# A change to a kernel

A Trainium2 kernel in raw Bass. Each change is traced through the code before it is run; then its result is given, and at the end why.

## The inputs

From the reference program:

~~~python
D_MODEL = 1024
BATCH = 1
SEQ = 512
DEPTH = 2
DEC_BATCH = 1
DEC_SEQ = 32
PAST_LEN = 512
CHUNK = 64
Q_BLOCK = 128
HEAD_DIM = 64
FOX_HEADS = 8
DIFF_HEADS = 4
RWKV_HEADS = 8
FOX_W = FOX_HEADS * HEAD_DIM
DIFF_W = DIFF_HEADS * 2 * HEAD_DIM
RWKV_W = RWKV_HEADS * HEAD_DIM
BRANCH_W = 512
N_BRANCH = 3
DECAY_LORA = 64
AAA_LORA = 64
GATE_LORA = 128
RWKV_IN = 3 * RWKV_W + DECAY_LORA + AAA_LORA + GATE_LORA
ROT_DIM = HEAD_DIM // 4
ROPE_THETA = 500000.0
N_MEM = 256
XATTN_HEADS = 4
XATTN_HEAD_DIM = 128
XATTN_W = XATTN_HEADS * XATTN_HEAD_DIM
FFN_HIDDEN = -(-8 * D_MODEL // (3 * 256)) * 256
IN_SPLITS = (FOX_W, FOX_W, FOX_W, FOX_HEADS, DIFF_W, DIFF_W, DIFF_W, RWKV_IN, N_BRANCH * D_MODEL)
IN_WIDTH = sum(IN_SPLITS)
RWKV_SPLITS = (RWKV_W, RWKV_W, RWKV_W, DECAY_LORA, AAA_LORA, GATE_LORA)
FORGET_BIAS_MEAN = 2.0
RMS_EPS = 1e-6
RWKV_GN_EPS = 64e-5
kernel_name = 'hybrid_fox_diff_rwkv7_stream_step'
~~~

The reference program's inputs, by name, type and shape:

~~~text
x_prompt: float32 [1, 512, 1024]
x_sample: float32 [1, 32, 1024]
mem_prompt: float32 [1, 256, 1024]
cache_fox_k: float32 [2, 1, 512, 8, 64]
cache_fox_v: float32 [2, 1, 512, 8, 64]
cache_fox_logf: float32 [2, 1, 512, 8]
cache_diff_k: float32 [2, 1, 512, 4, 2, 64]
cache_diff_v: float32 [2, 1, 512, 4, 128]
state_rwkv: float32 [2, 1, 8, 64, 64]
state_rwkv_shift: float32 [2, 1, 1792]
cache_mem_k: float32 [2, 1, 256, 4, 128]
cache_mem_v: float32 [2, 1, 256, 4, 128]
norm_mix_pre: float32 [2, 1024]
norm_mix_post: float32 [2, 1024]
w_in: float32 [2, 1024, 7944]
fox_forget_bias: float32 [2, 8]
diff_lambda: float32 [2, 4, 64]
diff_subln: float32 [2, 128]
rwkv_mu: float32 [2, 1792]
rwkv_w0: float32 [2, 512]
rwkv_w2: float32 [2, 64, 512]
rwkv_a0: float32 [2, 512]
rwkv_a2: float32 [2, 64, 512]
rwkv_g2: float32 [2, 128, 512]
rwkv_kk_scale: float32 [2, 512]
rwkv_ka: float32 [2, 512]
rwkv_rk: float32 [2, 8, 64]
rwkv_ln_gain: float32 [2, 512]
rwkv_ln_bias: float32 [2, 512]
w_branch: float32 [2, 3, 512, 1024]
w_out: float32 [2, 1024, 1024]
norm_x_pre: float32 [2, 1024]
norm_x_post: float32 [2, 1024]
norm_mem: float32 [2, 1024]
w_xq: float32 [2, 1024, 512]
w_xkv: float32 [2, 1024, 1024]
w_xo: float32 [2, 512, 1024]
norm_ffn_pre: float32 [2, 1024]
norm_ffn_post: float32 [2, 1024]
w_ffn_in: float32 [2, 1024, 5632]
w_ffn_out: float32 [2, 2816, 1024]
~~~

## The kernel

This version passes the check below. Parts that the changes do not touch are left out, as marked.

~~~python
from contextlib import ExitStack
import math
import numpy as np
import concourse.bass as bass
from concourse import mybir
F32 = mybir.dt.float32
BF16 = mybir.dt.bfloat16
F32R = mybir.dt.float32r
ACT = mybir.ActivationFunctionType
ALU = mybir.AluOpType
AX = mybir.AxisListType
ds = bass.ds
D_MODEL, SEQ, DEPTH, DEC_SEQ, PAST = 1024, 512, 2, 32, 512
CHUNK, HEAD_DIM, FOX_HEADS, DIFF_HEADS, RWKV_HEADS = 64, 64, 8, 4, 8
BRANCH_W, N_MEM, X_HEADS, X_DIM = 512, 256, 4, 128
FFN = -(-8 * D_MODEL // (3 * 256)) * 256
RWKV_IN = 3 * 512 + 64 + 64 + 128
IN_WIDTH = 3 * 512 + FOX_HEADS + 3 * 512 + RWKV_IN + 3 * D_MODEL
ROPE_THETA, RMS_EPS, GN_EPS = 500000.0, 1e-6, 64e-5
P = 128
T = SEQ + DEC_SEQ
HT = T // 2
KM = D_MODEL // P
TP = 9 * CHUNK
KF = FFN // P
RING = 4
FFO_SPLIT = (8, 7, 7)
U_IN, U_FORGET, U_MERGE, U_OUT, U_MEM, U_XQ, U_XO, U_FFI, U_FFO = 0, 38, 39, 87, 95, 103, 107, 115, 159
UNITS = U_FFO + 8 * len(FFO_SPLIT)
USES = [(UNITS - p + RING - 1) // RING for p in range(RING)]
V_MERGE, V_OUT, V_FFI, V_FFO = 38, 86, 94, 138
SPLITS = V_FFO + 8 * len(FFO_SPLIT)
X_SPLITS = 4 + 4 + 6 + 4
def unit_of(v):
    return v if v < V_MERGE else v + U_MERGE - V_MERGE if v < V_FFI else v + U_FFI - V_FFI
def depth_of(v):
    if V_MERGE <= v < V_OUT:
        return 8 if (v - V_MERGE) % 4 < 2 else 4
    return FFO_SPLIT[(v - V_FFO) % 3] if v >= V_FFO else 8
N_IN, N_MERGE, N_OUT, N_MEMKV, N_XQ, N_XO, N_FFI, N_FFO = 39, 48, 8, 8, 4, 8, 44, 8
G_IN = 0
G_MERGE = G_IN + N_IN
G_OUT = G_MERGE + N_MERGE
G_MEM = G_OUT + N_OUT
G_XQ = G_MEM + N_MEMKV
G_XO = G_XQ + N_XQ
G_FFI = G_XO + N_XO
G_FFO = G_FFI + N_FFI
TILES = G_FFO + N_FFO
R_FQ, R_FK, R_FV, R_DQ, R_DK, R_DV = (i * 512 for i in range(6))
R_RW = 3072
R_LW = R_RW + RWKV_IN
R_END = R_LW + 3 * 512
# ... lines 54 to 59 left out
NCONST = _n
_v = {}
NVEC_OF = {}
# ... lines 63 to 69 left out
NVEC = _n
FOX_TILES = tuple((0, i) for i in (0, 1, 4, 2, 3)) + tuple((1, i) for i in (0, 1, 2, 4, 3))
DIFF_TILES = (4, 0, 1, 2, 3)
RW_LOADS = 10
def constants():
    c = np.zeros((P, NCONST), np.float32)
    def put(name, a):
        c[:, _c[name][0]:_c[name][1]] = a
    i64 = np.eye(64, dtype=np.float32)
    put("ident", np.eye(P))
    put("stack", np.tile(np.vstack([i64, i64]), (1, 3)))
# ... lines 81 to 92 left out
    for name, m in (("up_d", -1.0 * ((r < s) & same)), ("up_s", r < s), ("up_i", r <= s),
                    ("lo_d", -1.0 * ((r > s) & same)), ("lo_o", (r > s) & ~same)):
        put(name, np.tile(np.vstack([m, m]), (1, 3)))
# ... lines 96 to 98 left out
    half = 8
# ... lines 100 to 108 left out
def build_program(nc, A, C_const, C_rope, O):
    (y_prompt, y_sample, p_fox_k, p_fox_v, p_fox_logf, p_diff_k, p_diff_v, p_state, p_shift, p_mem_k, p_mem_v,
     s_fox_k, s_fox_v, s_fox_logf, s_diff_k, s_diff_v, s_state, s_shift) = O
    proj_d = nc.dram_tensor("proj_scratch", (R_END, T), F32).ap()
    memn_d = nc.dram_tensor("memn_scratch", (P, KM * N_MEM), F32).ap()
    dcum_d = nc.dram_tensor("dcum_scratch", (2, FOX_HEADS, T + PAST), F32).ap()
    with ExitStack() as ctx:
        def sb(name, shape, dt=F32):
            return ctx.enter_context(nc.sbuf_tensor(name, shape, dt))
        def twins(name, shape):
            at = -(-nc.sbuf_base // 32) * 32
            t = sb(name, shape)
            return t, nc.alloc_sbuf_tensor_at(name + "_r", shape, F32R, offset=at)
        def sem(name):
            return ctx.enter_context(nc.semaphore(name))
        xT = sb("xT", [P, KM, T])
        hT, hTR = twins("hT", [P, KM, T])
        ring = sb("ring", [P, RING, 8, P])
        WHI = sb("WHI", [P, 2, 8, P], F32R)
        WLO = sb("WLO", [P, 2, 8, P], F32R)
        brT, brTR = twins("brT", [P, 12, T])
        CB = sb("CB", [P, NCONST])
# ... lines 131 to 134 left out
        VT = sb("VT", [P, P])
# ... lines 136 to 139 left out
        VR = sb("VR", [P, P])
        PLF = sb("PLF", [P, 4, 8])
        NU = 26000
        U, UR = twins("U", [P, NU])
        PS = ctx.enter_context(nc.psum_tensor("PS", [P, 8, 512], F32))
        def const(name):
            return CB[:, _c[name][0]:_c[name][1]]
        def vec(name, i):
            return VT[:, _v[name] + i:_v[name] + i + 1]
        def bank_on(b):
            return PS[:, b:min(b + 2, 8), :].rearrange("p a n -> p (a n)")
        def diff_scores(p, c):
            return pair(c) if DIFF_TILES[p] == 4 else PS[:, 2 * (p % 2) + c, :]
        def pair(q):
            return PS[:, 2 * q:2 * q + 2, :].rearrange("p a n -> p (a n)")
        def carver(start=0):
            at = [start]
            def carve(*dims, of=U):
                n = int(np.prod(dims))
                v = of[:, at[0]:at[0] + n]
                at[0] += n
                assert at[0] <= NU, at[0]
                if len(dims) == 1:
                    return v
                names = " ".join("abc"[:len(dims)])
                return v.rearrange(f"p ({names}) -> p {names}", **{"abc"[i]: d for i, d in enumerate(dims)})
            return carve
        cv = carver(0)
        SQ, RS = cv(KM, T), cv(T)
# ... lines 169 to 171 left out
        cv = carver(KM * T + T)
        EST = cv(2, 2, T)
        AF = cv(T)
        DC = cv(T + PAST)
        LFT = cv(5, 8)
        LFX = cv(T + PAST)
        NDC = cv(T + PAST)
        TZ = cv(2, T)
        ONES = cv(SEQ)
        HH, HL = cv(KM, T, of=UR), cv(KM, T, of=UR)
        cv = carver(0)
        FQ, FK = cv(2, T), cv(2, T + PAST)
        FVR, FPK = cv(2, T), cv(2, 4, HEAD_DIM)
        FVT, FKT = cv(2, 9, HEAD_DIM), cv(2, 5, HEAD_DIM)
        FP, FPT = cv(3, T), cv(2, 5 * P)
        FST = cv(3, 4)
        cv = carver(0)
        ROPE = cv(2, T)
        DQ, DK = cv(2, T), cv(2, T + PAST)
        DVR, DPK = cv(2, T), cv(2, 4, P)
        DVT, DKT = cv(2, 9, P), cv(2, 5, P)
        DPB = cv(3, 2, T)
        DPT = cv(2, 5 * P)
        DTMP, DO, DRS = cv(T), cv(T), cv(T)
        DST = cv(3, 8)
        cv = carver(0)
        LX = cv(2, T + 2)
        LT = cv(2, T + 1)
        LXS = cv(2, T)
        LW2, LG2 = cv(512), cv(512)
        LO = cv(12, T)
        cv = carver(0)
        W_RAW = cv(3, TP)
        Rx, Kx, Vx, LWx, Ax, Gx = (cv(TP) for _ in range(6))
        KR = cv(9, 2 * CHUNK)
        BE, KH = cv(9, CHUNK), cv(9, CHUNK)
        PL = [[cv(3, CHUNK) for _ in range(7)] for _ in range(3)]
        PZA, WWA = cv(2, TP), cv(2, TP)
        PZ, WW = ([a.rearrange("p a b -> p (a b)")[:, g * 384:(g + 1) * 384].rearrange("p (c n) -> p c n", c=3)
                   for g in range(3)] for a in (PZA, WWA))
        DCOL = cv(9)
        XS = cv(2, P)
        GN = KR.rearrange("p a b -> p (a b)")[:, 0:TP]
        BON = Rx
        bd_words = 27 * 3 * P + 12 * P
        BDALL = cv(bd_words)
        BD = [[BDALL[:, (g * 9 + s) * 3 * P:(g * 9 + s + 1) * 3 * P].rearrange("p (c n) -> p c n", c=3)
               for s in range(9)] for g in range(3)]
        BDS = BDALL[:, 27 * 3 * P:].rearrange("p (c n) -> p c n", c=12)
        Yx = Kx
        cv = carver(KM * T + T)
        YT, YL = cv(KM, T), carver(KM * T + T)(KM, T, of=UR)
        SG = cv(4, T)
        TM = cv(2, T)
        HX = cv(KM, T, of=UR)
        BH = cv(12, T, of=UR)
        YH = carver(0)(KM, T, of=UR)
        cv = carver(KM * T + T)
        MNT = cv(KM, N_MEM)
        MKV = cv(2, 2 * 512)
        CKT, CVT = cv(2, 512), cv(2, 512)
        MKT = cv(2, X_HEADS, N_MEM)
        QX = cv(X_HEADS, T)
        OX = cv(X_HEADS, T)
        XP, XPT = cv(3, N_MEM), cv(2, 2 * P)
        XST = cv(3, 4)
        cv = carver(0)
        GH, GL = cv(KF, T, of=UR), cv(KF, T, of=UR)
        HF, SGF = brTR[:, 0:KM, :], brT[:, KM:KM + 4, :]
        cv = carver(0)
        otok = cv(5, D_MODEL)
        consts_loaded, x_loaded, x_put_act, x_put_dve, setup_pe, setup_act, memn_stored = (
            sem(n) for n in ("consts_loaded", "x_loaded", "x_put_act", "x_put_dve", "setup_pe", "setup_act", "memn_stored"))
# ... lines 245 to 247 left out
        split_done, part_used, x_split = sem("split_done"), sem("part_used"), sem("x_split")
        tile_done, tile_freed_act, tile_freed_dve = sem("tile_done"), sem("tile_freed_act"), sem("tile_freed_dve")
# ... lines 250 to 253 left out
        est_stored, est_free = [sem("est_stored0"), sem("est_stored1")], sem("est_free")
# ... lines 255 to 278 left out
        rw_mm, rw_ev, rw_eva = ([sem(f"rw_{n}{g}") for g in range(3)] for n in ("mm", "ev", "eva"))
# ... lines 280 to 285 left out
            sem(n) for n in ("fx_rows", "shift_stored", "memn_loaded", "lo_w_loaded"))
        lam_summed, lf_ready_z, x_updated = sem("lam_summed"), sem("lf_ready_z"), sem("x_updated")
        y_ready, g_ready, x_done = sem("y_ready"), sem("g_ready"), sem("x_done")
        settled = sem("settled")
        NBAR = 10
        def settle(eng):
            eng.sem_inc(settled, 1)
        def phase_end(eng, l, k):
            settle(eng)
            eng.drain().then_inc(bar, 1)
            eng.wait_ge(bar, (l * NBAR + k + 1) * 4)
            settle(eng)
        def half(t, h):
            return t[:, h * HT:(h + 1) * HT]
        def mid(ap, n):
            return ap.rearrange("p (a n) -> p a n", a=1)
        block = ctx.enter_context(nc.Block())
        @block.sync
        def _(sp):
            with sp.Fori(0, DEPTH) as l:
                n = [0]
                last_use = [(split_done, l * SPLITS + 1)] * RING
                def unit(name, row, kn, col, use, width=P, branch=None):
                    pos = n[0] % RING
                    n[0] += 1
                    sp.wait_ge(*last_use[pos])
                    last_use[pos] = use
                    if branch is not None:
                        src = A[name][ds(l, 1), branch:branch + 1].rearrange("l i (k p) n -> p (l i k) n", p=P)
                    else:
                        src = A[name][ds(l, 1)].rearrange("l (k p) n -> p (l k) n", p=P)
                    sp.dma_start(ring[:, pos, 0:kn, 0:width],
                                 src[:, row:row + kn, col:col + width]).then_inc(slot_loaded[pos], 16)
                load = sp.dma_start
                def after_phase(k):
                    sp.wait_ge(bar, (l * NBAR + k + 1) * 4)
# ... lines 322 to 384 left out
                def tiles(g):
                    return tile_done, l * TILES + g
                def split(v):
                    return split_done, l * SPLITS + v + 2
# ... lines 389 to 419 left out
        def _(pe):
# ... lines 421 to 443 left out
            def norm_sums(l, k):
                for h in range(2):
                    for a in range(KM):
                        if h == 0 and a % 2 == 0:
                            pe.wait_ge(sq_act, l * 24 + 4 * k + a // 2 + 1)
                        if h == 0 and a % 2 == 1:
                            pe.wait_ge(sq_dve, l * 24 + 4 * k + a // 2 + 1)
                        ins = mm(half(PS[:, h, :], 0), ones[:, :], half(SQ[:, a, :], h),
                                 start=(a == 0), stop=(a == KM - 1))
                ins.then_inc(sums_done, 1)
            def use_slot(l, n):
                pe.wait_ge(slot_loaded[n % RING], 16 * (l * USES[n % RING] + n // RING + 1))
            def freed(l, g, it=0, per=0):
                pe.wait_ge(tile_freed_act, l * TILES + g + 1 + it * per)
                pe.wait_ge(tile_freed_dve, l * TILES + g + 1 + it * per)
            def dense(l, g, q, n, kn, rhs, width=P):
                use_slot(l, n)
                freed(l, g)
                for k in range(kn):
                    for h in range(2):
                        ins = mm(PS[0:width, 2 * q + h, 0:HT], ring[:, n % RING, k, 0:width], rhs(k, h),
                                 start=(k == 0), stop=(k == kn - 1))
                ins.then_inc(tile_done, 1)
            def dense_split(l, g, q, v, rhs, first=True, last=True, it=0, per=0, per_v=None, need=None):
                pe.wait_ge(split_done, l * SPLITS + v + 2 + it * (per if per_v is None else per_v))
                if first:
                    freed(l, g, it, per)
                kn = depth_of(v)
                for k in range(kn):
                    if need is not None and k % 2 == 0:
                        pe.wait_ge(x_split, l * X_SPLITS + need + k // 2 + 1)
                    whi, wlo = (w[:, v % 2, k, :] for w in (WHI, WLO))
                    xhi, xlo = rhs(k)
                    for n, (w, x) in enumerate(((whi, xhi), (whi, xlo), (wlo, xhi))):
                        for h in range(2):
                            ins = mm(PS[:, 2 * q + h, 0:HT], w, half(x, h), start=(first and k == 0 and n == 0),
                                     stop=(last and k == kn - 1 and n == 2))
                ins.then_inc(tile_done if last else part_used, 1)
            def of_h(k, h):
                return half(hT[:, k, :], h)
            with pe.Fori(0, DEPTH) as l:
                pe.wait_ge(vec_loaded, (l + 1) * 16 * 19)
# ... lines 486 to 488 left out
                phase_end(pe, l, 0)
                def in_tiles(it, j0, n):
                    for j in range(j0, j0 + n):
                        dense_split(l, G_IN + j, j % 4, j, lambda k: (HH[:, k, :], HL[:, k, :]), it=it, per=8,
                                    need=0 if j == 0 else None)
                with pe.Fori(0, 4) as it:
                    in_tiles(it, 0, 8)
                in_tiles(0, 32, 6)
                dense(l, G_IN + 38, 2, U_FORGET, 8, of_h, width=FOX_HEADS)
                pe.wait_ge(tile_freed_act, l * TILES + G_IN + 36 + 5)
                pe.wait_ge(tile_freed_dve, l * TILES + G_IN + 36 + 5)
                pe.wait_ge(plf_loaded, 16 * (l + 1))
                for b in range(4):
# ... lines 502 to 512 left out
                    def put_bank():
                        j = job[0]
                        job[0] += 1
                        pe.wait_ge(fx_put, g * 16 + j + 1)
                        settle(pe)
                        return PS[:, 4 + j % 2, :]
# ... lines 519 to 703 left out
                    def sums(src):
                        for s in range(2):
                            ins = mm(PS[:, 6 + s, 0:hp], const("bdones"), src[:, s * hp:(s + 1) * hp], start=True,
                                     stop=True)
                        return ins
# ... lines 709 to 712 left out
                    def three(gr, bank, at, step, pairs):
                        for c in range(3):
                            for n, (w, x) in enumerate(pairs):
                                x_c = x(c)
                                ins = mm(PS[:, bank, at + step * c:at + step * c + x_c.shape[-1]], w(c), x_c,
                                         start=(n == 0), stop=(n == len(pairs) - 1))
                        return ins
# ... lines 720 to 796 left out
                def of_branch(i):
                    return lambda k: (BH[:, 4 * i + k, :], brTR[:, 4 * i + k, :])
# ... lines 799 to 840 left out
                def x_scores(k):
                    h, i = divmod(k, 5)
                    if k >= 3:
                        pe.wait_ge(xa_exp, l * 20 + k - 2)
                    b, m = k % 3, (P if i < 4 else DEC_SEQ)
                    mm(PS[0:m, b, 0:N_MEM], QX[:, h, i * P:i * P + m], MKT[:, i // 4, h, :], start=True,
                       stop=True).then_inc(xa_scores, 1)
                def x_turn(k):
                    pe.wait_ge(xa_norm, l * 20 + k + 1)
                    pe.wait_ge(xa_put, l * 28 + 8 + max(k - 1, 0))
                    settle(pe)
                    m = P if k % 5 < 4 else DEC_SEQ
                    for t in range(2):
                        ins = tr(PS[:, 4 + k % 2, t * P:t * P + m], XP[0:m, k % 3, t * P:(t + 1) * P],
                                 ident[0:m, 0:m])
                    ins.then_inc(xa_turned, 1)
                def x_values(k):
                    h, i = divmod(k, 5)
                    pe.wait_ge(xa_put, l * 28 + 8 + k + 1)
                    if i == 0 and h >= 1:
                        pe.wait_ge(xa_evac, l * 4 + h)
                    m = P if i < 4 else DEC_SEQ
                    for t in range(2):
                        v = MKV[:, t, 512 + h * P:512 + (h + 1) * P] if i < 4 else CVT[:, t, h * P:(h + 1) * P]
                        ins = mm(PS[:, 6 + i // 4, (i % 4) * P:(i % 4) * P + m], v, XPT[:, k % 2, t * P:t * P + m],
                                 start=(t == 0), stop=(t == 1))
                    if i == 4:
                        ins.then_inc(xa_out, 1)
# ... lines 869 to 882 left out
                def ffn_in(it, n0, n_tiles):
                    for n in range(n0, n0 + n_tiles):
                        dense_split(l, G_FFI + n, n % 4, V_FFI + n, lambda k: (HF[:, k, :], hTR[:, k, :]), it=it, per=8,
                                    need=14 if n == 0 else None)
# ... lines 887 to 891 left out
                with pe.Fori(0, 2) as it:
                    for n in range(4):
                        k0 = 0
                        for part, kn in enumerate(FFO_SPLIT):
                            dense_split(l, G_FFO + n, n, V_FFO + 3 * n + part,
                                        lambda k, k0=k0: (GH[:, k0 + k, :], GL[:, k0 + k, :]), first=(part == 0),
                                        last=(part == 2), it=it, per=4, per_v=12)
                            k0 += kn
                phase_end(pe, l, 9)
                norm_sums(l, 5)
# ... lines 902 to 913 left out
        def _(act):
            def f(out, in_, func, **kw):
                return act.activation(out, in_, func, **kw)
            def copy(out, in_):
                return act.copy(out, in_)
# ... lines 919 to 936 left out
            for a in range(KM):
                act.wait_ge(setup_pe, KM + a + 1)
                copy(mnT[:, a, 0:P], PS[:, 2 * (a % 4), 0:P]).then_inc(x_put_act, 1)
            def norm_squares(l, k, src):
                for a in range(0, KM, 2):
                    f(SQ[:, a, :], src[:, a, :], ACT.Square).then_inc(sq_act, 1)
            def norm_rstd(l, k):
                act.wait_ge(sums_done, l * 6 + k + 1)
                for h in range(2):
                    f(half(RS, h), PS[:, h, 0:HT], ACT.Ln, scale=1.0 / D_MODEL, bias=eps[:, 0:1])
                act.drain()
                f(RS, RS, ACT.Exp, scale=-0.5)
                act.drain().then_inc(rstd_ready, 1)
            def tile(l, g, it=0, per=0):
                act.wait_ge(tile_done, l * TILES + g + 1 + it * per)
            with act.Fori(0, DEPTH) as l:
                act.wait_ge(vec_turned, l + 1)
# ... lines 954 to 957 left out
                norm_squares(l, 0, xT)
                norm_rstd(l, 0)
                phase_end(act, l, 0)
                def in_tiles(it, j0, n):
                    for j in range(n):
                        s = j % 2
                        act.wait_ge(est_free, l * 19 + j0 + j + 1 + it * 4)
                        for m in range(2):
                            n_ = 2 * (j0 + j) + m
                            tile(l, G_IN + n_, it, 8)
                            copy(half(EST[:, s, m, :], 0), PS[:, 2 * ((2 * j + m) % 4), 0:HT]) \
                                .then_inc(tile_freed_act, 1)
                with act.Fori(0, 4) as it:
                    in_tiles(it, 0, 4)
                in_tiles(0, 16, 3)
                act.wait_ge(lf_ready_z, l + 1)
                f(TZ[0:8, 1, :], TZ[0:8, 0, :], ACT.Abs)
                act.drain()
                f(TZ[0:8, 1, :], TZ[0:8, 1, :], ACT.Exp, scale=-1.0)
                act.drain()
                f(TZ[0:8, 1, :], TZ[0:8, 1, :], ACT.Ln, bias=1.0)
                act.drain().then_inc(tile_freed_act, 1)
                act.wait_ge(lf_turned, 2 * l + 2)
                copy(LFT[:, 0:4, :].rearrange("p a b -> p (a b)"), PS[:, 1, 0:32])
# ... lines 982 to 987 left out
                    def next_job():
                        j = job[0]
                        job[0] += 1
                        act.wait_ge(fx_turned, g * 16 + j + 1)
                        return PS[:, 4 + j % 2, :]
                    def fox_prologue(h):
                        for to in (FVT, FKT):
                            b = next_job()
                            copy(to[:, h, 0:4, :].rearrange("p a b -> p (a b)"), b[:, 0:256])
                            copy(to[0:DEC_SEQ, h, 4, :], b[0:DEC_SEQ, 256:320])
                            act.drain().then_inc(fx_put, 1)
                        b = next_job()
                        copy(FK[0:64, h, T:T + PAST], b[0:64, :]).then_inc(fx_put, 1)
                    def fox_exp(k):
                        i = FOX_TILES[k][1]
                        act.wait_ge(fx_max, g * 10 + k + 1)
                        m, n = (P, (i + 1) * P) if i < 4 else (DEC_SEQ, T)
                        f(FP[0:m, k % 3, 0:n], bank_on(k % 3)[0:m, 0:n], ACT.Exp, bias=FST[0:m, k % 3, 0:1],
                          accum_out=FST[0:m, k % 3, 1:2])
                        act.drain().then_inc(fx_exp, 1)
                    def fox_put(k):
                        i = FOX_TILES[k][1]
                        b = next_job()
                        if i < 4:
                            copy(FPT[:, k % 2, 0:(i + 1) * P], b[:, 0:(i + 1) * P]).then_inc(fx_put, 1)
                        else:
                            copy(FPT[:, k % 2, 0:P], b[:, 0:P])
                            copy(FPT[0:32, k % 2, P:P + 32], b[0:32, P:P + 32])
                            act.drain().then_inc(fx_put, 1)
# ... lines 1017 to 1085 left out
                with act.Fori(0, RWKV_HEADS // 2) as it:
                    g = act.snap(l * 4 + it)
                    KX = W_RAW[:, 0, :]
# ... lines 1089 to 1097 left out
                    def bd(gr, slot, src):
                        copy(BD[gr][slot][0:64, :, 0:64], src[0:64])
                        copy(BD[gr][slot][64:128, :, 64:128], src[64:128])
# ... lines 1101 to 1103 left out
                        def bank(i, at):
                            return PS[:, 2 * gr + i, at:at + 192].rearrange("p (c n) -> p c n", c=3)
# ... lines 1106 to 1174 left out
                for n in range(N_MEMKV):
                    s, t = divmod(n, 2)
                    tile(l, G_MEM + n)
                    copy(MKV[:, t, 256 * s:256 * s + 256], PS[:, 2 * (n % 4), 0:256]).then_inc(tile_freed_act, 1)
                for n in range(N_XQ):
                    tile(l, G_XQ + n)
                    f(half(QX[:, n, :], 0), PS[:, 2 * (n % 4), 0:HT], ACT.Copy, scale=X_DIM ** -0.5) \
                        .then_inc(tile_freed_act, 1)
                phase_end(act, l, 7)
                for j in range(8):
# ... lines 1185 to 1199 left out
                for n in range(N_XO):
                    tile(l, G_XO + n)
                    copy(half(hT[:, n, :], 0), PS[:, 2 * (n % 4), 0:HT]).then_inc(tile_freed_act, 1)
                phase_end(act, l, 8)
                norm_squares(l, 3, hT)
# ... lines 1205 to 1208 left out
                def sigmoids(it, s0, n_slots):
                    for s in range(s0, s0 + n_slots, 2):
                        for m in range(2):
                            n = 2 * s + m
                            tile(l, G_FFI + n, it, 8)
                            for h in range(2):
                                f(half(SGF[:, (s + m) % 4, :], h), PS[:, 2 * (n % 4) + h, 0:HT], ACT.Sigmoid)
                            act.drain().then_inc(tile_freed_act, 1 if m == 0 else 3)
                with act.Fori(0, 5) as it:
                    sigmoids(it, 0, 4)
                sigmoids(0, 20, 2)
                with act.Fori(0, 2) as it:
                    for m in range(4):
                        tile(l, G_FFO + m, it, 4)
                        copy(hT[:, ds(it * 4 + m, 1), 0:HT], mid(PS[:, 2 * m, 0:HT], HT)).then_inc(tile_freed_act, 1)
                phase_end(act, l, 9)
                norm_squares(l, 5, hT)
                norm_rstd(l, 5)
# ... lines 1227 to 1235 left out
        def _(dve):
# ... lines 1237 to 1265 left out
            def norm_squares(l, k, src):
                for a in range(1, KM, 2):
                    tt(SQ[:, a, :], src[:, a, :], src[:, a, :], ALU.mult).then_inc(sq_dve, 1)
            def prenorm(l, k, gain):
                dve.wait_ge(rstd_ready, l * 6 + k + 1)
                for a in range(KM):
                    stt(hT[:, a, :], xT[:, a, :], vec(gain, a), RS, ALU.mult, ALU.mult).then_inc(h_ready, 1)
            def postnorm(l, k, gain):
                dve.wait_ge(rstd_ready, l * 6 + k + 1)
                for a in range(KM):
                    stt(hT[:, a, :], hT[:, a, :], vec(gain, a), RS, ALU.mult, ALU.mult)
                dve.drain()
                for a in range(KM):
                    tt(xT[:, a, :], xT[:, a, :], hT[:, a, :], ALU.add)
                dve.drain().then_inc(x_updated, 1)
            def tile(l, g, it=0, per=0):
                dve.wait_ge(tile_done, l * TILES + g + 1 + it * per)
            def take_high(hi, src):
                copy(hi, src)
            def split_unit(l, v, it=0, per=0):
                n, kn = unit_of(v), depth_of(v)
                hi, lo, w = (x.rearrange("p k n -> p (k n)")
                             for x in (WHI[:, v % 2, 0:kn, :], WLO[:, v % 2, 0:kn, :], ring[:, n % RING, 0:kn, :]))
                dve.wait_ge(slot_loaded[n % RING], 16 * (l * USES[n % RING] + n // RING + 1 + it * (per // RING)))
                take_high(hi, w)
                dve.drain()
                tt(lo, w, hi.bitcast(F32), ALU.subtract)
                dve.drain().then_inc(split_done, 1)
            def split_x(src, hi, lo, tiles):
                for a in range(0, tiles, 2):
                    hi_a, lo_a, src_a = (x[:, a:a + 2, :].rearrange("p a n -> p (a n)") for x in (hi, lo, src))
                    take_high(hi_a, src_a)
                    dve.drain()
                    tt(lo_a, src_a, hi_a.bitcast(F32), ALU.subtract).then_inc(x_split, 1)
            with dve.Fori(0, DEPTH) as l:
                dve.wait_ge(vec_loaded, (l + 1) * 16 * 19)
# ... lines 1302 to 1314 left out
                split_unit(l, 1)
                prenorm(l, 0, "norm_mix_pre")
                phase_end(dve, l, 0)
                split_x(hT, HH, HL, KM)
                def in_tiles(it, j0, n):
                    for j in range(n):
                        s = j % 2
                        dve.wait_ge(est_free, l * 19 + j0 + j + 1 + it * 4)
                        for m in range(2):
                            n_ = 2 * (j0 + j) + m
                            tile(l, G_IN + n_, it, 8)
                            split_unit(l, n_ + 2, it, 8)
                            copy(half(EST[:, s, m, :], 1), PS[:, 2 * ((2 * j + m) % 4) + 1, 0:HT]) \
                                .then_inc(tile_freed_dve, 1)
                with dve.Fori(0, 4) as it:
                    in_tiles(it, 0, 4)
                in_tiles(0, 16, 3)
# ... lines 1332 to 1335 left out
                dve.drain().then_inc(lf_ready_z, 1)
                dve.wait_ge(tile_freed_act, l * TILES + G_IN + 39 + 4)
                stt(AF[0:8, :], TZ[0:8, 0, :], 0.0, TZ[0:8, 1, :], ALU.min, ALU.subtract)
                dve.drain().then_inc(lf_ready, 1)
# ... lines 1340 to 1358 left out
                with dve.Fori(0, FOX_HEADS // 2) as it:
                    g = dve.snap(l * 4 + it)
                    def fox_max(k):
                        h, i = FOX_TILES[k]
                        m, n = (P, (i + 1) * P) if i < 4 else (DEC_SEQ, T)
                        dve.wait_ge(fx_scores, g * 10 + k + 1)
                        dve.tensor_reduce(FST[0:m, k % 3, 0:1], bank_on(k % 3)[0:m, 0:n], AX.X, ALU.max,
                                          negate=True).then_inc(fx_max, 1)
                    def fox_norm(k):
                        h, i = FOX_TILES[k]
                        m, n = (P, (i + 1) * P) if i < 4 else (DEC_SEQ, T)
                        dve.wait_ge(fx_exp, g * 10 + k + 1)
                        dve.reciprocal(FST[0:m, k % 3, 2:3], FST[0:m, k % 3, 1:2])
                        dve.drain()
                        ts(FP[0:m, k % 3, 0:n], FP[0:m, k % 3, 0:n], FST[0:m, k % 3, 2:3], None, ALU.mult) \
                            .then_inc(fx_norm, 1)
                    def fox_scale(h):
                        dve.wait_ge(fx_loaded[h], (g + 1) * 16 * 7)
                        ts(FQ[0:64, h, :], FQ[0:64, h, :], HEAD_DIM ** -0.5, None, ALU.mult).then_inc(fx_scaled, 1)
                    def fox_evac(h):
                        dve.wait_ge(fx_out, g * 2 + h + 1)
                        r = slice(64 * h, 64 * h + 64)
                        copy(brT[r, ds(it, 1), :], mid(pair(3)[r, 0:T], T)).then_inc(fx_evac, 1)
# ... lines 1382 to 1455 left out
                with dve.Fori(0, RWKV_HEADS // 2) as it:
                    g = dve.snap(l * 4 + it)
                    X = (Rx, Kx, Vx)
                    DIF = KR.rearrange("p a b -> p (a b)")
                    BEf, KHf = (z.rearrange("p a b -> p (a b)") for z in (BE, KH))
                    T0, T1, T2 = (W_RAW[:, i, :] for i in range(3))
                    L, LM = PZA[:, 0, :], PZA[:, 1, :]
                    EL, EN, EM = WWA[:, 0, :], WWA[:, 1, :], PZA[:, 1, :]
                    def dvec(name, i):
                        return VT[:, ds(it + (_v[name] + i), 1)]
# ... lines 1466 to 1470 left out
                    def differences(i, dif):
                        raw = W_RAW[:, i, :]
                        tt(dif[:, 0:T + 1], raw[:, 0:T + 1], raw[:, 1:T + 2], ALU.subtract)
                    def shifted(i, dif):
                        raw, mu = W_RAW[:, i, :], dvec("rwkv_mu", 4 * i)
                        stt(X[i][:, 0:SEQ], dif[:, 0:SEQ], mu, raw[:, 1:SEQ + 1], ALU.mult, ALU.add)
                        stt(X[i][:, SEQ:T], dif[:, SEQ + 1:T + 1], mu, raw[:, SEQ + 2:T + 2], ALU.mult, ALU.add)
# ... lines 1478 to 1523 left out
                        def v3(a):
                            return a.rearrange("p (c n) -> p c n", c=3)
                        def c3(name):
                            return v3(const(name))
                        def bank(i, at, n=64):
                            return v3(PS[:, 2 * gr + i, at:at + 3 * n])
# ... lines 1530 to 1651 left out
                for n in range(N_XQ):
                    tile(l, G_XQ + n)
                    ts(half(QX[:, n, :], 1), PS[:, 2 * (n % 4) + 1, 0:HT], X_DIM ** -0.5, None, ALU.mult) \
                        .then_inc(tile_freed_dve, 1)
                phase_end(dve, l, 7)
                def x_evac(h):
                    dve.wait_ge(xa_out, l * 4 + h + 1)
                    copy(OX[:, h, :], pair(3)[:, 0:T]).then_inc(xa_evac, 1)
                for k in range(21):
                    if k < 20:
                        m = P if k % 5 < 4 else DEC_SEQ
                        dve.wait_ge(xa_scores, l * 20 + k + 1)
                        dve.tensor_reduce(XST[0:m, k % 3, 0:1], PS[0:m, k % 3, 0:N_MEM], AX.X, ALU.max,
                                          negate=True).then_inc(xa_max, 1)
                    if k >= 1:
                        j = k - 1
# ... lines 1668 to 1676 left out
                for n in range(N_XO):
                    tile(l, G_XO + n)
                    copy(half(hT[:, n, :], 1), PS[:, 2 * (n % 4) + 1, 0:HT]).then_inc(tile_freed_dve, 1)
                phase_end(dve, l, 8)
                norm_squares(l, 3, hT)
# ... lines 1682 to 1688 left out
                def products(it, s0, n_slots):
                    for s in range(s0, s0 + n_slots, 2):
                        for n in (2 * s, 2 * s + 1):
                            tile(l, G_FFI + n, it, 8)
                            split_unit(l, V_FFI + n + 2, it, 8)
                        for m in range(2):
                            n = 2 * s + m
                            sg = SGF[:, (s + m) % 4, :]
                            tile(l, G_FFI + n + 2, it, 8)
                            split_unit(l, V_FFI + n + 4, it, 8)
                            dve.wait_ge(tile_freed_act, l * TILES + G_FFI + n + 1 + 4 + it * 8)
                            for h in range(2):
                                tt(half(sg, h), PS[:, 2 * (n % 4) + h, 0:HT], half(sg, h), ALU.mult)
                            dve.drain()
                            for h in range(2):
                                tt(half(sg, h), PS[:, 2 * ((n + 2) % 4) + h, 0:HT], half(sg, h), ALU.mult)
                            dve.drain().then_inc(tile_freed_dve, 1 if m == 0 else 3)
                            g_hi, g_lo = (x[:, s + m:s + m + 1, :] if isinstance(it, int) else
                                          x[:, ds(it * 4 + (s + m), 1), :] for x in (GH, GL))
                            take_high(g_hi, mid(sg, T))
                            dve.drain()
                            tt(g_lo, mid(sg, T), g_hi.bitcast(F32), ALU.subtract)
                with dve.Fori(0, 5) as it:
                    products(it, 0, 4)
                products(0, 20, 2)
                dve.drain().then_inc(g_ready, 1)
                for v in range(24):
# ... lines 1716 to 1718 left out
                    else:
                        dve.wait_ge(part_used, l * 16 + 2 * n + part + 1)
                    if v + 2 < 24:
                        split_unit(l, V_FFO + v + 2)
                    if part == 2:
                        copy(half(hT[:, n, :], 1), PS[:, 2 * (n % 4) + 1, 0:HT]).then_inc(tile_freed_dve, 1)
                phase_end(dve, l, 9)
                norm_squares(l, 5, hT)
                postnorm(l, 5, "norm_ffn_post")
                dve.sem_inc(x_done, 1)
        @block.gpsimd
        def _(pool):
            dma = pool.dma_start
            def wait(sem_, value):
                pool.wait_ge(sem_, value)
                settle(pool)
# ... lines 1735 to 1744 left out
            with pool.Fori(0, DEPTH) as l:
                for name, row in _v.items():
# ... lines 1747 to 1752 left out
                    else:
                        src = a.rearrange("l (r c) -> (l r) c", c=P)
                    dma(VR[row:row + n, :], src).then_inc(vec_loaded, 16)
                dma(small[0:8, 20:21], A["fox_forget_bias"][ds(l, 1)].rearrange("l h -> h l"),
                    allow_slow_non_contiguous=True).then_inc(vec_loaded, 16)
                dma(lam4[:, :, :].rearrange("p a b -> p (a b)"),
                    A["diff_lambda"][ds(l, 1)].rearrange("l a b -> l (a b)").to_broadcast([P, 256])) \
# ... lines 1760 to 1765 left out
                phase_end(pool, l, 0)
                def store_tiles(it, j0, n):
                    for j in range(n):
                        c = l * TILES + G_IN + 2 * (j0 + j) + 2 + 4 + it * 8
                        wait(tile_freed_act, c)
                        wait(tile_freed_dve, c)
                        rows = proj_d[ds(it * 1024 + (j0 + j) * 256, 256), :] if not isinstance(it, int) else \
                            proj_d[(j0 + j) * 256:(j0 + j) * 256 + 256, :]
                        dma(rows.rearrange("(m p) t -> p m t", p=P), EST[:, j % 2, :, :]) \
                            .then_inc(est_stored[j % 2], 16)
                        wait(est_stored[j % 2], 16 * (l * (10 - j % 2) + (j0 + j) // 2 + 1 + it * 2))
                        pool.sem_inc(est_free, 1)
# ... lines 1778 to 1869 left out
_INS = ['x_prompt', 'x_sample', 'mem_prompt', 'cache_fox_k', 'cache_fox_v', 'cache_fox_logf', 'cache_diff_k',
# ... lines 1871 to 1875 left out
_L = DEPTH
_OUTS = [(1, SEQ, D_MODEL), (1, DEC_SEQ, D_MODEL),
# ... lines 1878 to 1881 left out
def kernel(**inputs):
# ... lines 1883 to 1888 left out
    for name in _INS:
        a = _np.ascontiguousarray(inputs[name])
        arrays[f"in_{name}_dram"] = a
        args[name] = nc.dram_tensor(f"in_{name}_dram", a.shape, _mybir.dt.from_np(a.dtype), kind="ExternalInput").ap()
    tables = []
    for name, a in zip(("const", "rope"), constants()):
        arrays[f"in_{name}_dram"] = a
        tables.append(nc.dram_tensor(f"in_{name}_dram", a.shape, _mybir.dt.from_np(a.dtype), kind="ExternalInput").ap())
    outs = [nc.dram_tensor(f"out_{i}_dram", shape, _mybir.dt.float32, kind="ExternalOutput").ap()
# ... lines 1898 to 1902 left out
~~~

## The check

Each version is built for the chip and then run in the instruction-level simulator with its race detector on. The run must end, and the outputs must be finite and agree with the reference within bounds. A version can fail by a data race, a semaphore race, a deadlock, NaN or inf, wrong values, a read of memory that it has not written, or a refusal by the build. The simulator fills memory that was never written with NaN and refuses most reads of bytes that still belong to an earlier tile.

## Change 1, to the kernel above

~~~diff
--- before.py
+++ after.py
@@ -23,6 +23,10 @@
 KM = D_MODEL // P
 TP = 9 * CHUNK
 KF = FFN // P
+LO_A = 90
+LO_C = HT - LO_A
+SEG_A, SEG_C = HT + LO_A, 2 * LO_C
+TW = 2 * T
 RING = 4
 FFO_SPLIT = (8, 7, 7)
 U_IN, U_FORGET, U_MERGE, U_OUT, U_MEM, U_XQ, U_XO, U_FFI, U_FFO = 0, 38, 39, 87, 95, 103, 107, 115, 159
@@ -178,7 +182,7 @@
         NDC = cv(T + PAST)
         TZ = cv(2, T)
         ONES = cv(SEQ)
-        HH, HL = cv(KM, T, of=UR), cv(KM, T, of=UR)
+        HW = cv(KM, TW, of=UR)
         cv = carver(0)
         FQ, FK = cv(2, T), cv(2, T + PAST)
         FVR, FPK = cv(2, T), cv(2, 4, HEAD_DIM)
@@ -236,8 +240,9 @@
         XP, XPT = cv(3, N_MEM), cv(2, 2 * P)
         XST = cv(3, 4)
         cv = carver(0)
-        GH, GL = cv(KF, T, of=UR), cv(KF, T, of=UR)
+        GW = cv(KF, TW, of=UR)
         HF, SGF = brTR[:, 0:KM, :], brT[:, KM:KM + 4, :]
+        REST = carver(NU - 2 * T)(2, T)
         cv = carver(0)
         otok = cv(5, D_MODEL)
         consts_loaded, x_loaded, x_put_act, x_put_dve, setup_pe, setup_act, memn_stored = (
@@ -286,6 +291,7 @@
             sem(n) for n in ("fx_rows", "shift_stored", "memn_loaded", "lo_w_loaded"))
         lam_summed, lf_ready_z, x_updated = sem("lam_summed"), sem("lf_ready_z"), sem("x_updated")
         y_ready, g_ready, x_done = sem("y_ready"), sem("g_ready"), sem("x_done")
+        rest_put = sem("rest_put")
         settled = sem("settled")
         NBAR = 10
         def settle(eng):
@@ -297,6 +303,11 @@
             settle(eng)
         def half(t, h):
             return t[:, h * HT:(h + 1) * HT]
+        def packed(x, k):
+            row = x[:, k, :] if isinstance(k, int) else x[:, k, :].rearrange("p a n -> p (a n)")
+            ab = row[:, 0:2 * SEG_A].rearrange("p (s n) -> p s n", s=2)
+            c = row[:, 2 * SEG_A:TW].rearrange("p (s n) -> p s n", s=2)
+            return ab[:, :, 0:HT], ab[:, :, HT:SEG_A], c
         def mid(ap, n):
             return ap.rearrange("p (a n) -> p a n", a=1)
         block = ctx.enter_context(nc.Block())
@@ -479,6 +490,23 @@
                             ins = mm(PS[:, 2 * q + h, 0:HT], w, half(x, h), start=(first and k == 0 and n == 0),
                                      stop=(last and k == kn - 1 and n == 2))
                 ins.then_inc(tile_done if last else part_used, 1)
+            def dense_packed(l, g, q, v, x, first=True, last=True, it=0, per=0, per_v=None, need=None):
+                pe.wait_ge(split_done, l * SPLITS + v + 2 + it * (per if per_v is None else per_v))
+                if first:
+                    freed(l, g + 2, it, per)
+                kn = depth_of(v)
+                for k in range(kn):
+                    if need is not None and k % 2 == 0:
+                        pe.wait_ge(x_split, l * X_SPLITS + need + k // 2 + 1)
+                    whi, wlo = (w[:, v % 2, k, :] for w in (WHI, WLO))
+                    row = x(k)
+                    start, stop = first and k == 0, last and k == kn - 1
+                    for b in range(2):
+                        mm(PS[:, 3 * q + b, 0:SEG_A], whi, row[:, b * SEG_A:(b + 1) * SEG_A], start=start, stop=False)
+                    mm(PS[:, 3 * q + 2, 0:SEG_C], whi, row[:, 2 * SEG_A:TW], start=start, stop=stop)
+                    for b in range(2):
+                        ins = mm(PS[:, 3 * q + b, 0:HT], wlo, row[:, b * SEG_A:b * SEG_A + HT], start=False, stop=stop)
+                ins.then_inc(tile_done if last else part_used, 1)
             def of_h(k, h):
                 return half(hT[:, k, :], h)
             with pe.Fori(0, DEPTH) as l:
@@ -489,11 +517,12 @@
                 phase_end(pe, l, 0)
                 def in_tiles(it, j0, n):
                     for j in range(j0, j0 + n):
-                        dense_split(l, G_IN + j, j % 4, j, lambda k: (HH[:, k, :], HL[:, k, :]), it=it, per=8,
-                                    need=0 if j == 0 else None)
+                        dense_packed(l, G_IN + j, j % 2, j, lambda k: HW[:, k, :], it=it, per=8,
+                                     need=0 if j == 0 else None)
                 with pe.Fori(0, 4) as it:
                     in_tiles(it, 0, 8)
                 in_tiles(0, 32, 6)
+                freed(l, G_IN + 37 + 4)
                 dense(l, G_IN + 38, 2, U_FORGET, 8, of_h, width=FOX_HEADS)
                 pe.wait_ge(tile_freed_act, l * TILES + G_IN + 36 + 5)
                 pe.wait_ge(tile_freed_dve, l * TILES + G_IN + 36 + 5)
@@ -893,9 +922,9 @@
                     for n in range(4):
                         k0 = 0
                         for part, kn in enumerate(FFO_SPLIT):
-                            dense_split(l, G_FFO + n, n, V_FFO + 3 * n + part,
-                                        lambda k, k0=k0: (GH[:, k0 + k, :], GL[:, k0 + k, :]), first=(part == 0),
-                                        last=(part == 2), it=it, per=4, per_v=12)
+                            dense_packed(l, G_FFO + n, n % 2, V_FFO + 3 * n + part,
+                                         lambda k, k0=k0: GW[:, k0 + k, :], first=(part == 0),
+                                         last=(part == 2), it=it, per=4, per_v=12)
                             k0 += kn
                 phase_end(pe, l, 9)
                 norm_sums(l, 5)
@@ -937,6 +966,11 @@
             for a in range(KM):
                 act.wait_ge(setup_pe, KM + a + 1)
                 copy(mnT[:, a, 0:P], PS[:, 2 * (a % 4), 0:P]).then_inc(x_put_act, 1)
+            def put_rest(q):
+                to = REST[:, q, :].rearrange("p (s n) -> p s n", s=2)
+                copy(to[:, :, 0:LO_A], PS[:, 3 * q:3 * q + 2, HT:SEG_A])
+                copy(to[:, :, LO_A:HT], PS[:, 3 * q + 2, 0:SEG_C].rearrange("p (s n) -> p s n", s=2))
+                act.drain().then_inc(rest_put, 1)
             def norm_squares(l, k, src):
                 for a in range(0, KM, 2):
                     f(SQ[:, a, :], src[:, a, :], ACT.Square).then_inc(sq_act, 1)
@@ -958,18 +992,16 @@
                 norm_squares(l, 0, xT)
                 norm_rstd(l, 0)
                 phase_end(act, l, 0)
-                def in_tiles(it, j0, n):
+                act.sem_inc(tile_freed_act, 38)
+                def rests(it, n):
                     for j in range(n):
-                        s = j % 2
-                        act.wait_ge(est_free, l * 19 + j0 + j + 1 + it * 4)
-                        for m in range(2):
-                            n_ = 2 * (j0 + j) + m
-                            tile(l, G_IN + n_, it, 8)
-                            copy(half(EST[:, s, m, :], 0), PS[:, 2 * ((2 * j + m) % 4), 0:HT]) \
-                                .then_inc(tile_freed_act, 1)
+                        tile(l, G_IN + j, it, 8)
+                        put_rest(j % 2)
                 with act.Fori(0, 4) as it:
-                    in_tiles(it, 0, 4)
-                in_tiles(0, 16, 3)
+                    rests(it, 8)
+                for j in range(32, 38):
+                    tile(l, G_IN + j)
+                    put_rest(j % 2)
                 act.wait_ge(lf_ready_z, l + 1)
                 f(TZ[0:8, 1, :], TZ[0:8, 0, :], ACT.Abs)
                 act.drain()
@@ -1217,10 +1249,10 @@
                 with act.Fori(0, 5) as it:
                     sigmoids(it, 0, 4)
                 sigmoids(0, 20, 2)
-                with act.Fori(0, 2) as it:
-                    for m in range(4):
-                        tile(l, G_FFO + m, it, 4)
-                        copy(hT[:, ds(it * 4 + m, 1), 0:HT], mid(PS[:, 2 * m, 0:HT], HT)).then_inc(tile_freed_act, 1)
+                act.sem_inc(tile_freed_act, N_FFO)
+                for n in range(N_FFO):
+                    tile(l, G_FFO + n)
+                    put_rest(n % 2)
                 phase_end(act, l, 9)
                 norm_squares(l, 5, hT)
                 norm_rstd(l, 5)
@@ -1291,6 +1323,22 @@
                 dve.drain()
                 tt(lo, w, hi.bitcast(F32), ALU.subtract)
                 dve.drain().then_inc(split_done, 1)
+            def sum_packed(out, q, need):
+                dve.wait_ge(rest_put, need)
+                o = out.rearrange("p (s n) -> p s n", s=2)
+                return tt(o, PS[:, 3 * q:3 * q + 2, 0:HT], REST[:, q, :].rearrange("p (s n) -> p s n", s=2), ALU.add)
+            def split_packed(src, to, tiles):
+                for a in range(0, tiles, 2):
+                    for t in (a, a + 1):
+                        hi, _, _ = packed(to, t)
+                        take_high(hi, src[:, t, :].rearrange("p (s n) -> p s n", s=2))
+                    dve.drain()
+                    for t in (a, a + 1):
+                        hi, lo_a, lo_c = packed(to, t)
+                        x = src[:, t, :].rearrange("p (s n) -> p s n", s=2)
+                        tt(lo_a, x[:, :, 0:LO_A], hi.bitcast(F32)[:, :, 0:LO_A], ALU.subtract)
+                        ins = tt(lo_c, x[:, :, LO_A:HT], hi.bitcast(F32)[:, :, LO_A:HT], ALU.subtract)
+                    ins.then_inc(x_split, 1)
             def split_x(src, hi, lo, tiles):
                 for a in range(0, tiles, 2):
                     hi_a, lo_a, src_a = (x[:, a:a + 2, :].rearrange("p a n -> p (a n)") for x in (hi, lo, src))
@@ -1315,7 +1363,7 @@
                 split_unit(l, 1)
                 prenorm(l, 0, "norm_mix_pre")
                 phase_end(dve, l, 0)
-                split_x(hT, HH, HL, KM)
+                split_packed(hT, HW, KM)
                 def in_tiles(it, j0, n):
                     for j in range(n):
                         s = j % 2
@@ -1324,8 +1372,7 @@
                             n_ = 2 * (j0 + j) + m
                             tile(l, G_IN + n_, it, 8)
                             split_unit(l, n_ + 2, it, 8)
-                            copy(half(EST[:, s, m, :], 1), PS[:, 2 * ((2 * j + m) % 4) + 1, 0:HT]) \
-                                .then_inc(tile_freed_dve, 1)
+                            sum_packed(EST[:, s, m, :], m, l * 46 + n_ + 1 + it * 8).then_inc(tile_freed_dve, 1)
                 with dve.Fori(0, 4) as it:
                     in_tiles(it, 0, 4)
                 in_tiles(0, 16, 3)
@@ -1703,11 +1750,12 @@
                             for h in range(2):
                                 tt(half(sg, h), PS[:, 2 * ((n + 2) % 4) + h, 0:HT], half(sg, h), ALU.mult)
                             dve.drain().then_inc(tile_freed_dve, 1 if m == 0 else 3)
-                            g_hi, g_lo = (x[:, s + m:s + m + 1, :] if isinstance(it, int) else
-                                          x[:, ds(it * 4 + (s + m), 1), :] for x in (GH, GL))
-                            take_high(g_hi, mid(sg, T))
+                            g_hi, g_a, g_c = packed(GW, s + m if isinstance(it, int) else ds(it * 4 + (s + m), 1))
+                            x = sg.rearrange("p (s n) -> p s n", s=2)
+                            take_high(g_hi, x)
                             dve.drain()
-                            tt(g_lo, mid(sg, T), g_hi.bitcast(F32), ALU.subtract)
+                            tt(g_a, x[:, :, 0:LO_A], g_hi.bitcast(F32)[:, :, 0:LO_A], ALU.subtract)
+                            tt(g_c, x[:, :, LO_A:HT], g_hi.bitcast(F32)[:, :, LO_A:HT], ALU.subtract)
                 with dve.Fori(0, 5) as it:
                     products(it, 0, 4)
                 products(0, 20, 2)
@@ -1721,7 +1769,7 @@
                     if v + 2 < 24:
                         split_unit(l, V_FFO + v + 2)
                     if part == 2:
-                        copy(half(hT[:, n, :], 1), PS[:, 2 * (n % 4) + 1, 0:HT]).then_inc(tile_freed_dve, 1)
+                        sum_packed(hT[:, n, :], n % 2, l * 46 + 38 + n + 1).then_inc(tile_freed_dve, 1)
                 phase_end(dve, l, 9)
                 norm_squares(l, 5, hT)
                 postnorm(l, 5, "norm_ffn_post")
~~~

### Trace

1. Hunks in order.
- Constants: LO_A=90, LO_C=182, SEG_A=362, SEG_C=364, TW=1088.
- `HW` replaces HH/HL and `GW` replaces GH/GL in UR; `REST` is new in U.
- New semaphore `rest_put`; new helper `packed`.
- PE: `dense_packed` on banks 3q..3q+2 for the input tiles and FFO, plus an extra `freed` before the forget tile.
- ACT: `put_rest`, `sem_inc(tile_freed_act, 38)`, `rests`, then `sem_inc(tile_freed_act, N_FFO)` and eight puts.
- DVE: `sum_packed` and `split_packed`; `products` writes GW; the EST and hT evacuations become full-width sums.

2. Layout of a row. T=544, HT=272. Segment 0 is 0:362 (hi 272, lo 90), segment 1 is 362:724, and c is 724:1088 = 2×182. `packed` returns hi as [P,2,272], lo_a as [P,2,90], lo_c as [P,2,182]. In `dense_packed`, bank 3q+b takes whi times 362 columns, bank 3q+2 takes whi times 364, and wlo times hi adds onto 0:272 from `b * SEG_A`. These are the same three products as before. Each output is within 512 columns.

3. Do the accumulation bits hold? At k=0 each bank gets one start matmul covering all its used columns. The wlo matmul has `start=False` and comes later in order, so it adds where bits are set. Parts 1 and 2 of FFO have first=False, so nothing clears. Columns 272:362 never see a stop in their own matmul, but the Trainium skill's PSUM page says `last_mm` has no observable effect. The bank's final wlo matmul does carry stop. The values are right.

4. Space. HW starts at 4896+2176+544+1056+40+1056+1056+1088+512=12424 and ends at 12424+8704=21128. GW is 22×1088=23936. REST is 26000-1088=24912 to 26000. Neither overlaps REST, and SBUF does not grow.

5. Does REST disturb another phase? The merge carver ends at 23392. The RWKV carver reaches 14089 at `BDALL`, which ends at 25993, with BDS from 24457. So REST overwrites part of BDS outside the RWKV phase. If zero blocks of BDS were set only once at setup, this would leave garbage. The lines that zero BDALL are left out. The old HH/HL (to 21128), BH and GH/GL already covered most of the block-diagonal area in every layer, so BD must be refilled per layer; BDS is a tail of that same `BDALL`. A fault here is not shown, but the point rests on an unseen line.

6. Two-buffer gating in the input phase. The old `freed(l,g)` with an offset of 4 freed tile g-4. Now `freed(l, g + 2)` waits for g+3 = 4+(g-1), meaning tiles through g-2 are freed by DVE. Tile 0 needs 3, base 4. Tile 2 needs 5, after tile 0. Tile 37 needs 40, after tile 35. q=j%2 survives the loop since it steps by 8. The ACT counter is already at 42, so only the DVE counter orders. Does DVE's free cover ACT's reads? `sum_packed` waits on `rest_put`, incremented by `act.drain()` after both copies, so it does. ACT and DVE never read the same bank together.

7. `rest_put` counts. Per layer ACT adds 38+8=46. DVE needs l*46+n_+1+it*8: the first is 1, it=2 j=1 m=0 (n_=2) gives 19 for tile 18, the last is 38. FFO needs 39..46, then layer 1 starts at 47. They agree.

8. REST reuse: can put n+2 overwrite REST[q] while DVE reads for tile n? ACT waits for tile n+2, whose PE start waited on DVE's free of n, carried by the very tt that reads REST. Closed.

9. EST. DVE now writes both halves; it keeps `est_free`. Pool waits both counters for c=2(j0+j)+2+4, and the DVE one covers both tiles. ACT no longer touches EST, so its dropped wait protected nothing.

10. Forget tile. It uses bank 4, last used by tile 37 (banks 3..5). `freed(l, G_IN + 37 + 4)` waits 42=4+38, all tiles freed. The transposes into low banks follow it. The ACT counter is 42; ACT's Ln drain makes 43, which DVE's `G_IN + 39 + 4` wait needs. The old meaning is kept.

11. FFI to FFO. FFI tiles 40..43 fill banks 0..7. FFO tile 0 writes banks 0..2 and waits G_FFO+3. DVE's counter is G_FFO+1 after m=0 and G_FFO+4 after m=1, so it opens only when all four are free. Tile 1 waits G_FFO+4, the same. Tile 7 (it=1, n=3) waits G_FFO+10 = tiles through 5. ACT ends at G_FFO+12, equal to the next group's base.

12. Can `sem_inc(tile_freed_act, N_FFO)` run ahead of the last sigmoids and satisfy DVE's wait G_FFI+46? A sequencer increment is not a completion signal after an engine instruction, as the skill's PSUM page warns. Here the instruction just before is a drain with its own increment, and a drain waits for the engine to go idle. The passing kernel has the same shape at `dve.drain().then_inc(x_updated, 1)` then `dve.sem_inc(x_done, 1)`, but there the semaphores differ. If the drain holds the sequencer, as its purpose says, the order is fixed. Some doubt remains. The increment of 38 comes after a barrier, with no ACT increments of that semaphore pending.

13. Deadlock in FFO? At part 2 of tile n, DVE splits v+2=3n+4 and then waits for ACT, which needs only tile_done n. PE tile n+1 parts 0 and 1 have their weights. Tile n+2 waits for DVE's free of n. No cycle. In the input phase DVE splits n_+2 before summing, likewise fine.

14. `split_packed`: the increment sits on the last of four lo subtractions. hi is drained before; the four write disjoint bytes. The skill calls VectorE's queue strict FIFO, and the pipe takes them in order, so the last completing implies the others. x_split rises 4 times per call, matching X_SPLITS' first 4. PE waits k//2+1.

15. `products`: hi is written, drained, then both lo parts are formed from `sg`. The drain before `g_ready` covers the tail. SGF slots recur after four slots; ACT's tile for them needed later DVE frees, issued after drains. With `ds`, the row has a=1, so merging is legal. 22 rows cover 5×4+2.

16. Legality. `sum_packed` has one PSUM and one SBUF input, and fp32 output. ACT reads PSUM into SBUF. The matmul operands `HW` and `GW` are F32R bytes written under UR. hT is written by DVE in FFO only after tile_done, past PE's FFI reads of hTR.

17. Weighing. No printed line gives a fault. The riskiest new access is ACT's write of REST[q], closed by `freed(l, g + 2, it, per)` together with DVE's free on the reading tt. Remaining doubts are the unseen zeroing of BDS, the order of `sem_inc` after the drain, and the detector's view of the four undrained subtractions. The forecast is a pass.

Verdict before the run: it passes the check (chance of passing: 83 in 100).

### Result

The version passed the check. It also gave the right result on a Trainium2 chip.

## Why change 1 passed

A near version was refused by the build:

~~~text
AssertionError: tensor_tensor: in0 and in1 cannot both be in PSUM; an instruction reads at most one non-scalar input from PSUM (copy one to SBUF first)
  line 1248, in build_program: @block.vector
  line 1360, in _: in_tiles(it, 0, 4)
  line 1358, in in_tiles: sum_packed(EST[:, s, m, :], m).then_inc(tile_freed_dve, 1)
  line 1311, in sum_packed: tt(o[:, :, LO_A:HT], b[:, :, LO_A:HT], c, ALU.add)
~~~

From that version to this one:

~~~diff
--- before.py
+++ after.py
@@ -243,4 +243,5 @@
         GW = cv(KF, TW, of=UR)
         HF, SGF = brTR[:, 0:KM, :], brT[:, KM:KM + 4, :]
+        REST = carver(NU - 2 * T)(2, T)
         cv = carver(0)
         otok = cv(5, D_MODEL)
@@ -291,4 +292,5 @@
         lam_summed, lf_ready_z, x_updated = sem("lam_summed"), sem("lf_ready_z"), sem("x_updated")
         y_ready, g_ready, x_done = sem("y_ready"), sem("g_ready"), sem("x_done")
+        rest_put = sem("rest_put")
         settled = sem("settled")
         NBAR = 10
@@ -965,4 +967,9 @@
                 act.wait_ge(setup_pe, KM + a + 1)
                 copy(mnT[:, a, 0:P], PS[:, 2 * (a % 4), 0:P]).then_inc(x_put_act, 1)
+            def put_rest(q):
+                to = REST[:, q, :].rearrange("p (s n) -> p s n", s=2)
+                copy(to[:, :, 0:LO_A], PS[:, 3 * q:3 * q + 2, HT:SEG_A])
+                copy(to[:, :, LO_A:HT], PS[:, 3 * q + 2, 0:SEG_C].rearrange("p (s n) -> p s n", s=2))
+                act.drain().then_inc(rest_put, 1)
             def norm_squares(l, k, src):
                 for a in range(0, KM, 2):
@@ -987,4 +994,13 @@
                 phase_end(act, l, 0)
                 act.sem_inc(tile_freed_act, 38)
+                def rests(it, n):
+                    for j in range(n):
+                        tile(l, G_IN + j, it, 8)
+                        put_rest(j % 2)
+                with act.Fori(0, 4) as it:
+                    rests(it, 8)
+                for j in range(32, 38):
+                    tile(l, G_IN + j)
+                    put_rest(j % 2)
                 act.wait_ge(lf_ready_z, l + 1)
                 f(TZ[0:8, 1, :], TZ[0:8, 0, :], ACT.Abs)
@@ -1235,4 +1251,7 @@
                 sigmoids(0, 20, 2)
                 act.sem_inc(tile_freed_act, N_FFO)
+                for n in range(N_FFO):
+                    tile(l, G_FFO + n)
+                    put_rest(n % 2)
                 phase_end(act, l, 9)
                 norm_squares(l, 5, hT)
@@ -1305,10 +1324,8 @@
                 tt(lo, w, hi.bitcast(F32), ALU.subtract)
                 dve.drain().then_inc(split_done, 1)
-            def sum_packed(out, q):
-                b = PS[:, 3 * q:3 * q + 2, :]
-                c = PS[:, 3 * q + 2, 0:SEG_C].rearrange("p (s n) -> p s n", s=2)
+            def sum_packed(out, q, need):
+                dve.wait_ge(rest_put, need)
                 o = out.rearrange("p (s n) -> p s n", s=2)
-                tt(o[:, :, LO_A:HT], b[:, :, LO_A:HT], c, ALU.add)
-                return tt(o[:, :, 0:LO_A], b[:, :, 0:LO_A], b[:, :, HT:SEG_A], ALU.add)
+                return tt(o, PS[:, 3 * q:3 * q + 2, 0:HT], REST[:, q, :].rearrange("p (s n) -> p s n", s=2), ALU.add)
             def split_packed(src, to, tiles):
                 for a in range(0, tiles, 2):
@@ -1356,5 +1373,5 @@
                             tile(l, G_IN + n_, it, 8)
                             split_unit(l, n_ + 2, it, 8)
-                            sum_packed(EST[:, s, m, :], m).then_inc(tile_freed_dve, 1)
+                            sum_packed(EST[:, s, m, :], m, l * 46 + n_ + 1 + it * 8).then_inc(tile_freed_dve, 1)
                 with dve.Fori(0, 4) as it:
                     in_tiles(it, 0, 4)
@@ -1753,5 +1770,5 @@
                         split_unit(l, V_FFO + v + 2)
                     if part == 2:
-                        sum_packed(hT[:, n, :], n % 2).then_inc(tile_freed_dve, 1)
+                        sum_packed(hT[:, n, :], n % 2, l * 46 + 38 + n + 1).then_inc(tile_freed_dve, 1)
                 phase_end(dve, l, 9)
                 norm_squares(l, 5, hT)
~~~

The easiest place to break is the addition of the packed partial sums. `dense_packed` leaves the hi·hi and lo·hi parts in columns 0:272 of banks `3 * q` and `3 * q + 1`. The hi·lo part sits in `HT:SEG_A` of those banks and in bank `3 * q + 2`, so both addends start in PSUM.

The near version added them directly, `tt(o[:, :, LO_A:HT], b[:, :, LO_A:HT], c, ALU.add)`, with `b` and `c` both cut from `PS`. The message names that line and gives the rule: an instruction reads at most one non-scalar input from PSUM. Its second `tt` broke the same rule. The Trainium skill's page on PSUM adds that the chip reads the second such input as zeros with no error (not run here).

This version has ScalarE copy the hi·lo part with `put_rest` into `REST`, in SBUF, so the add has one input in each memory. The hand-over is ordered: `act.drain().then_inc(rest_put, 1)` follows both copies and `dve.wait_ge(rest_put, need)` precedes the add. The counts match at 38 + 8 = 46 per layer.

Reuse of banks and `REST` is held by `freed(l, g + 2, it, per)`. Tile 2 waits for 5, the base 4 plus VectorE's release of tile 0, and that release rides on the add itself.

The trace in hindsight. The forecast was right. Step 16 closes the risk the near version met (one PSUM and one SBUF input); steps 6, 7 and 8 close the hand-over it required, and their counts recount correctly.

Step 10: "It uses bank 4" is false. `dense` with q=2 writes `2 * q + h`, banks 4 and 5; both lie in tile 37's banks 3 to 5, so the wait for 42 still covers them.

Step 5 rested on left-out lines and a guess that "BD must be refilled per layer"; the old buffers ended at 23936, below BDS at 24457. Step 12 rested on an assumption about the drain. The pass, with the right chip result, shows that neither these nor the four undrained subtractions of step 14 caused a failure in these runs; it does not prove the sequencer's order.

To carry over. When a matmul packing change leaves partial sums side by side in PSUM, check that each VectorE add takes at most one tensor input from PSUM. If one part is staged in SBUF, check the staging count and that the PSUM the add reads and the staging slot are released only once the add has completed.
